# A change to a kernel

A Trainium2 kernel in raw Bass. Each change is traced through the code before it is run; then its result is given, and at the end why.

## The inputs

From the reference program:

~~~python
D_MODEL = 2048
BATCH = 1
SEQ = 256
DEPTH = 1
DEC_BATCH = 8
DEC_SEQ = 1
PAST_LEN = 2048
PAGE_SIZE = 128
A_HEADS = 12
A_HD = 64
A_W = A_HEADS * A_HD
BRANCHES = ((128, 1), (512, 4), (2048, 16))
MAX_WIN = max(w for w, _ in BRANCHES)
A_SCALE = A_HD ** -0.5
NUM_BUCKETS = 32
MAX_DISTANCE = MAX_WIN
POOL_WINDOWS = (2, 4, 8, 16)
POOL_G = len(POOL_WINDOWS)
POOL_W = D_MODEL - A_W
POOL_C = POOL_W // POOL_G
POOL_HIST = max(POOL_WINDOWS) - 1
IN_W = 3 * A_W + POOL_W
N_MEM = 256
X_HEADS = 4
X_HD = 128
X_W = X_HEADS * X_HD
X_SCALE = X_HD ** -0.5
N_GROUPS = 4
E_PER_GROUP = 8
N_EXPERTS = N_GROUPS * E_PER_GROUP
TOP_K = 2
D_EXPERT = 512
MOE_BLOCK = 128
EPS = 1e-6
kernel_name = "hymba_dilated_pool_hmoe_step"
~~~

The reference program's inputs, by name, type and shape:

~~~text
x_prompt: float32 [1, 256, 2048]
x_sample: float32 [8, 1, 2048]
cache_win_k: float32 [1, 8, 2048, 12, 64]
cache_win_v: float32 [1, 8, 2048, 12, 64]
state_pool: float32 [1, 8, 15, 1280]
cache_mem_k: float32 [1, 8, 256, 4, 128]
cache_mem_v: float32 [1, 8, 256, 4, 128]
mem_prompt: float32 [1, 256, 2048]
rel_bias: float32 [32, 12]
norm_mix_g: float32 [1, 2048]
w_in: float32 [1, 2048, 3584]
q_norm_g: float32 [1, 64]
k_norm_g: float32 [1, 64]
pool_w: float32 [1, 4, 320, 320]
pool_scale: float32 [1, 1280]
w_out: float32 [1, 2048, 2048]
norm_cross_g: float32 [1, 2048]
norm_mem_g: float32 [1, 2048]
w_cq: float32 [1, 2048, 512]
w_ck: float32 [1, 2048, 512]
w_cv: float32 [1, 2048, 512]
cq_norm_g: float32 [1, 128]
ck_norm_g: float32 [1, 128]
w_co: float32 [1, 512, 2048]
norm_ffn_g: float32 [1, 2048]
w_rg: float32 [1, 2048, 4]
b_rg: float32 [1, 4]
w_re: float32 [1, 2048, 32]
b_re: float32 [1, 32]
w_e_gate: float32 [1, 32, 2048, 512]
w_e_up: float32 [1, 32, 2048, 512]
w_e_down: float32 [1, 32, 512, 2048]
~~~

## The kernel

This version passes the check below. Parts that the changes do not touch are left out, as marked.

~~~python
from contextlib import ExitStack
import math
import numpy as np
import concourse.bass as bass
from concourse import mybir
F32 = mybir.dt.float32
I32 = mybir.dt.int32
U32 = mybir.dt.uint32
ALU = mybir.AluOpType
ACT = mybir.ActivationFunctionType
AX = mybir.AxisListType
P = 128
D = 2048
KT = D // P
SEQ = 256
PT = SEQ // P
NB = 8
TOK = SEQ + NB
TC = SEQ + 32
H, HD = 12, 64
AW = H * HD
# ... lines 22 to 27 left out
WB = 2048
NM = 256
XH, XD = 4, 128
XW = XH * XD
# ... lines 32 to 47 left out
def bias_columns(dist):
    dist = np.asarray(dist)
    out = np.zeros((NBUCKET + 1, len(dist)), np.float32)
    for c, d in enumerate(dist):
# ... lines 52 to 70 left out
def constants():
# ... lines 72 to 85 left out
    full = np.zeros((PG, SEQ, SEQ), np.float32)
    for g, w in enumerate(POOL_WINDOWS):
        for t in range(SEQ):
# ... lines 89 to 95 left out
    for g, w in enumerate(POOL_WINDOWS):
# ... lines 97 to 99 left out
    for i in range(4):
        for h in range(H):
            part("mask")[32 * i + h, h * HD:(h + 1) * HD] = 1.0
        for h in range(XH):
# ... lines 104 to 108 left out
def hybrid_decoder_layer(nc, a):
    with ExitStack() as ctx:
        def sem(name):
            return ctx.enter_context(nc.semaphore(name))
        def sb(name, shape, dt=F32):
            return ctx.enter_context(nc.sbuf_tensor(name, shape, dt))
        bias_dram = nc.dram_tensor("bias_rows", (H, 384), F32, kind="Internal").ap()
        xn_dram = nc.dram_tensor("moe_in", (4 * TOK, D // 4), F32, kind="Internal").ap()
        TABLE = 2 * P * -(-(NBLK + 1) * BLK // (2 * P))
        table = nc.dram_tensor("moe_table", (TABLE, 4), U32, kind="Internal").ap()
        ys_dram = nc.dram_tensor("moe_out", (NBLK * BLK, D), F32, kind="Internal").ap()
        ring = sb("ring", [P, 3, 8192])
# ... lines 121 to 128 stand in the diff
        s_in = sb("s_in", [P, 3, 2, P])
        psm = sb("psm", [P, 2, NDEC])
        moec = sb("moec", [P, 2 * NE + 3 + OVB + 12])
        quarters = sb("quarters", [P, 3, 4], U32)
        row_i = sb("row_i", [P, 1], U32)
        zero_i = sb("zero_i", [P, TABLE // P * 4], U32)
        poolsc = sb("poolsc", [P, 2, PG, NB])
        sel = sb("sel", [P, 4])
        gT = sb("gT", [P, 4, KT])
        gqk = sb("gqk", [P, 2, HD])
        gxx = sb("gxx", [P, 2, XD])
        psc = sb("psc", [P, PW // P])
        st = sb("st", [P, 152])
        slot_i = sb("slot_i", [P, 2, 3], U32)
        gates = sb("gates", [P, 2, 3])
        ov_i = sb("ov_i", [1, OVB + 1], I32)
        slot2 = ring[:, 2, :]
        mixT = slot2[:, 0:KT * TC].rearrange("p (k t) -> p k t", k=KT)
        hmT = slot2[:, 0:KT * NM].rearrange("p (k t) -> p k t", k=KT)
        AFTER_MIX = KT * TC
# ... lines 149 to 155 stand in the diff
        hankel = qkt_flat
        ohp = qkt_flat[:, 0:384]
        ohs = qkt_flat[:, 384:384 + NDEC]
        brow = qkt_flat[:, 768:768 + 384]
        sq = qkt_flat[:, 1536:1536 + 2 * AW]
        zf = z[:].rearrange("p t n -> p (t n)")
        CK, CV, IN0 = 0, 1, 2
        POOLW = IN0 + NCH
        WOUT = POOLW + 1
        CQ, CO = WOUT + 4, WOUT + 5
        pslot = ring[:, POOLW % 2, :]
# ... lines 167 to 174 left out
        h_flat = hT[:].rearrange("p k t -> p (k t)")
        kbuf, vbuf = ([r[:, lo:lo + 3 * AW].rearrange("p (t n) -> p t n", t=3) for r, lo in rs]
                      for rs in (((slot2, 0), (slot2, 3 * AW)), ((h_flat, 0), (h_flat, 3 * AW), (qkt_flat, 0))))
        norm_dump = h_flat[:, 0:D]
        mask = after_mix[:, 0:AW]
        masked = after_mix[:, AW:2 * AW]
        memr = zf[:, 0:2 * D].rearrange("p (t n) -> p t n", t=2)
        msq = zf[:, 2 * D:2 * D + XW]
        mk = z[:, 2, IN_W - 4 * XW:IN_W - 2 * XW].rearrange("p (t n) -> p t n", t=2)
        mv = z[:, 2, IN_W - 2 * XW:IN_W].rearrange("p (t n) -> p t n", t=2)
        xq = zf[:, 0:3 * XW].rearrange("p (t n) -> p t n", t=3)
        xqT = zf[:, 1536:1536 + XH * SEQ].rearrange("p (h t) -> p h t", h=XH)
        xsq = zf[:, 2560:2560 + XW]
        oT = slot2[:, 0:XH * TC].rearrange("p (h t) -> p h t", h=XH)
        xprb = slot2[:, 1152:2176].rearrange("p (b j) -> p b j", b=2)
# ... lines 190 to 195 stand in the diff
        M0 = 3 * D
        ffn_dump = zf[:, M0 + 900:M0 + 900 + D]
        wr = zf[:, M0:M0 + KT * 36].rearrange("p (k n) -> p k n", k=KT)
        b36 = zf[0:36, M0 + 576:M0 + 577]
        LT = zf[0:36, M0 + 580:M0 + 580 + TOK]
        rt = zf[:, M0 + 900:M0 + 900 + 1600]
        xe = zf[:, M0 + 2560:M0 + 3072]
        XT = zf[:, M0 + 3072:M0 + 3584].rearrange("p (j s) -> p j s", j=4)
# ... lines 204 to 210 stand in the diff
        w_landed = [sem("w_landed0"), sem("w_landed1")]
        v_filled, v_freed = sem("v_filled"), sem("v_freed")
        a_filled, a_freed = sem("a_filled"), sem("a_freed")
        dve_seq = sem("dve_seq")
        squared, mean_ready, root_ready, diag_ready = sem("squared"), sem("mean_ready"), sem("root_ready"), sem("diag_ready")
        zeros_ready, pads_ready = sem("zeros_ready"), sem("pads_ready")
        table_zeroed, xn_stored, row_i_landed = sem("table_zeroed"), sem("xn_stored"), sem("row_i_landed")
        block_known = sem("block_known")
        brow_stored, bias_landed = sem("brow_stored"), sem("bias_landed")
        qk_normed, mk_normed, xq_normed = sem("qk_normed"), sem("mk_normed"), sem("xq_normed")
        keys_stored, rows_stored, stored = sem("keys_stored"), sem("rows_stored"), sem("stored")
        copied = sem("copied")
        biased, exped, probs_ready = sem("biased"), sem("exped"), sem("probs_ready")
        poolc_landed, state_landed = sem("poolc_landed"), sem("state_landed")
        key_landed = [sem(f"key_landed{i}") for i in range(2)]
        val_landed = [sem(f"val_landed{i}") for i in range(3)]
        xkv_landed = [sem(f"xkv_landed{i}") for i in range(XKVB)]
        keys_used, vals_used = sem("keys_used"), sem("vals_used")
        s_biased, s_exped, s_probs = sem("s_biased"), sem("s_exped"), sem("s_probs")
        mask_landed = sem("mask_landed")
        mem_landed = [sem("mem_landed0"), sem("mem_landed1")]
        mem_stored, mv_landed = sem("mem_stored"), sem("mv_landed")
        router_landed = sem("router_landed")
        xn_ready, exp_in, exp_out = sem("xn_ready"), sem("exp_in"), sem("exp_out")
        pairs_ready, over_cols_ready = sem("pairs_ready"), sem("over_cols_ready")
        slots_ready, scattered = sem("slots_ready"), sem("scattered")
        xe_landed = sem("xe_landed")
        gu_landed, gu_used = [sem("gu_landed0"), sem("gu_landed1")], [sem("gu_used0"), sem("gu_used1")]
        dn_landed, dn1_landed, dn_used = sem("dn_landed"), sem("dn1_landed"), sem("dn_used")
        xt_filled, xt_ready = sem("xt_filled"), sem("xt_ready")
        gate_exp, hid_seq, hid_ready = sem("gate_exp"), sem("hid_seq"), sem("hid_ready")
        hidT_filled, hidT_ready = sem("hidT_filled"), sem("hidT_ready")
        y_ready, y_stored = sem("y_ready"), sem("y_stored")
        y_gathered = [sem(f"y_gathered{i}") for i in range(6)]
        x_final = sem("x_final")
        cdr = a["const"]
        def cc(name, p=P):
            lo, hi = CONST_AT[name]
            return cdr[0:p, lo:hi]
        def wk(i):
            return ring[:, i % 2, :].rearrange("p (k n) -> p k n", k=KT)
# ... lines 252 to 257 left out
        FLIPS = H * SEQ // 512
        A_MEM = 4
        A_QKT = A_MEM + 2 * NCH + 6
        A_ATT = A_QKT + 2 * H
        A_SEL = A_ATT + 2 + 10 + 2 + 1
        A_DEC = A_ATT + 2 + 20 + 2
        A_XQT = A_DEC + 2 + 2
        V_MK = 2 + 8 + 1
        V_PRE = V_MK + 1 + 12
        QUERIES = {4: (0, 1, 2), 5: (3, 4, 5), 6: (6, 7)}
        V_QUERY = {4: 2 * 2, 5: 2 * 5, 6: 2 * 8}
        V_IN = V_PRE + NCH + FLIPS + 2 * NB
        V_WOUT = V_IN + 2 + H + 4 + 12
        V_CQ = V_WOUT + 12 + 1
        V_XP = V_CQ + XH
# ... lines 273 to 278 stand in the diff
            elif i < POOLW:
                n = i - IN0
                eng.wait_ge(v_filled, V_PRE + n + 1 + (FLIPS if n > 1 else 0) + V_QUERY.get(n, 0))
            elif i == POOLW:
                eng.wait_ge(a_filled, A_DEC - 1)
            elif i < CQ:
                eng.wait_ge(v_filled, V_WOUT - 12 + 3 * (i - WOUT + 1))
            else:
                eng.wait_ge(v_filled, {CQ: V_CQ, CO: V_CO}[i])
# ... lines 288 to 297 left out
        def _(sp):
            def big(i):
                if i >= 2:
                    piece_used(sp, i - 2)
                done = w_landed[i % 2]
                if IN0 <= i < POOLW:
                    n = i - IN0
                    src = a["w_in"][0][:, 512 * n:512 * n + 512].rearrange("(p k) n -> p k n", k=KT)
# ... lines 306 to 314 left out
                elif WOUT <= i < CQ:
                    n = i - WOUT
                    src = a["w_out"][0][:, 512 * n:512 * n + 512].rearrange("(k p) n -> p k n", p=P)
                elif i < CO:
                    w = {CK: "w_ck", CV: "w_cv", CQ: "w_cq"}[i]
                    src = a[w][0].rearrange("(p k) n -> p k n", k=KT)
                else:
                    src = a["w_co"][0].rearrange("(k p) n -> p k n", p=P)
                    sp.dma_start(ring[:, i % 2, :].rearrange("p (k n) -> p k n", k=XH), src).then_inc(done, 16)
                    return
                sp.dma_start(wk(i), src).then_inc(done, 16)
            for t in range(2):
                sp.dma_start(memr[:, t], a["mem_prompt"][0, P * t:P * t + P]).then_inc(mem_landed[t], 16)
            for dst, src in ((ident[:], cc("ident")), (rb[0:NBUCKET], a["rel_bias"]),
# ... lines 329 to 331 left out
                sp.dma_start(dst, src).then_inc(const_landed, 16)
            sp.wait_ge(zeros_ready, 1)
            for i in range(4):
                sp.dma_start(rbs[0:NBUCKET, i, 0:H], a["rel_bias"]).then_inc(const_landed, 16)
            for i, g in enumerate(("norm_mix_g", "norm_mem_g", "norm_cross_g", "norm_ffn_g")):
                sp.dma_start(gT[:, i, :], a[g][0].rearrange("(p k) -> p k", k=KT)).then_inc(const_landed, 16)
            for i, g in enumerate(("q_norm_g", "k_norm_g")):
                sp.dma_start(gqk[:, i, :], a[g].to_broadcast([P, HD])).then_inc(const_landed, 16)
            for i, g in enumerate(("cq_norm_g", "ck_norm_g")):
# ... lines 341 to 344 left out
            sp.dma_start(x3[:, 0:2, :], a["x_prompt"][0].rearrange("(t p) n -> p t n", p=P)).then_inc(x_landed, 16)
            sp.wait_ge(zeros_ready, 2)
            sp.dma_start(x3[0:NB, 2, :], a["x_sample"][:, 0]).then_inc(x_landed, 16)
            big(1)
            sp.wait_ge(v_freed, 2)
            sp.dma_start(bias_dram[:, :], brow[0:H, :]).then_inc(brow_stored, 16)
            sp.wait_ge(brow_stored, 16)
            sp.dma_start(hankel.rearrange("p (h j) -> p h j", h=H),
                         bass.AP(tensor=bias_dram.tensor, offset=0, ap=[[1, P], [384, H], [1, SEQ]]))\
# ... lines 354 to 361 left out
            for dst, src in ((a["win_k_prompt"][0, 0].rearrange("(t p) h e -> p t (h e)", p=P), z[:, 0:2, AW:2 * AW]),
                             (a["win_k_sample"][0, :, WB - 1].rearrange("b h e -> b (h e)"), z[0:NB, 2, AW:2 * AW])):
                sp.dma_start(dst, src).then_inc(keys_stored, 16)
            for i in range(IN0 + 6, POOLW + 1):
                big(i)
            piece_used(sp, POOLW - 2)
            sp.dma_start(state[0:NB * HIST, :], a["state_pool"][0].rearrange("b s n -> (b s) n")).then_inc(state_landed, 16)
            sp.wait_ge(a_freed, A_MEM + 2 * NCH)
            sp.wait_ge(v_freed, V_IN)
            for dst, src in ((a["win_v_prompt"][0, 0].rearrange("(t p) h e -> p t (h e)", p=P), z[:, 0:2, 2 * AW:3 * AW]),
# ... lines 372 to 374 left out
                sp.dma_start(dst, src).then_inc(rows_stored, 16)
            sp.wait_ge(keys_stored, 2 * 16)
            sp.wait_ge(a_freed, A_QKT)
            sp.dma_start(poolc, cc("pool")).then_inc(poolc_landed, 16)
            sp.wait_ge(rows_stored, 4 * 16)
            for i in range(WOUT, CO + 1):
                big(i)
                if i == WOUT + 2:
                    sp.wait_ge(mem_stored, 2 * 16)
                    sp.dma_start(mv, a["mem_v_prompt"][0, 0].rearrange("(t p) h e -> p t (h e)", p=P)).then_inc(mv_landed, 16)
                    for w, lo, n in (("w_rg", 0, NG), ("w_re", NG, NE)):
# ... lines 386 to 418 stand in the diff
            n_over = sp.value_load(ov_i[0:1, OVB:OVB + 1], min_val=0, max_val=OVB)
            with sp.If(n_over > 0):
                with sp.Fori(NE, NBLK) as i:
                    expert_weights(i, sp.value_load(ov_i[0:1, bass.ds(i - NE, 1)], min_val=0, max_val=NE - 1))
            for t in range(3):
                sp.wait_ge(x_final, t + 1)
                if t < 2:
                    sp.dma_start(a["y_prompt"][0, t * P:(t + 1) * P, :], x3[:, t, :]).then_inc(stored, 16)
                else:
                    sp.dma_start(a["y_sample"][:, 0], x3[0:NB, 2, :]).then_inc(stored, 16)
# ... lines 429 to 434 left out
        def _(pool):
            pool.wait_ge(zeros_ready, 3)
            pool.dma_start(table.rearrange("(p r) c -> p (r c)", p=P), zero_i[:]).then_inc(table_zeroed, 16)
            def cache_copy(i):
                b, kv = i // 2, i % 2
                src = a[("cache_win_k", "cache_win_v")[kv]][0, b, 1:WB].rearrange("s h e -> (s h e)")
                dst = a[("win_k_sample", "win_v_sample")[kv]][0, b, 0:WB - 1].rearrange("s h e -> (s h e)")
                pool.dma_start(dst.rearrange("(p f) -> p f", p=96), src.rearrange("(p f) -> p f", p=96)).then_inc(copied, 16)
            for i in range(5):
                piece_used(pool, CK + i)
# ... lines 445 to 461 left out
            piece_used(pool, POOLW - 1)
            pool.wait_ge(a_freed, A_MEM + 2 * NCH)
            for b in range(NB):
                if b == 2:
                    for i in range(7, 9):
                        cache_copy(i)
                    pool.wait_ge(biased, H)
                    pool.dma_start(mask, cc("mask")).then_inc(mask_landed, 16)
                    pool.wait_ge(a_freed, A_ATT)
# ... lines 471 to 473 left out
            pool.dma_start(a["pool_sample"][0, :, 0:HIST - 1], a["state_pool"][0, :, 1:HIST]).then_inc(copied, 16)
            pool.wait_ge(a_freed, A_DEC)
            pool.dma_start(xmask, cc("xmask")).then_inc(mask_landed, 16)
            for i in range(9, 11):
                cache_copy(i)
            piece_used(pool, WOUT)
            for j in range(2 * NB):
# ... lines 481 to 487 stand in the diff
                        pool.wait_ge(keys_used, NB + j - XKVB + 1)
                    else:
                        pool.wait_ge(vals_used, j - XKVB + 1)
                c = a[("cache_mem_k", "cache_mem_v")[kv]][0, b].rearrange("(t p) h e -> p t (h e)", p=P)
                pool.dma_start(xkv[j % XKVB], c).then_inc(xkv_landed[j % XKVB], 16)
            pool.wait_ge(xn_ready, 2)
            pool.dma_start(xn_dram[0:4 * SEQ].rearrange("(t p c) n -> p t (c n)", t=2, c=4), xn[:, 0:2, :]).then_inc(xn_stored, 16)
            pool.wait_ge(xn_ready, 3)
            pool.dma_start(xn_dram[4 * SEQ:].rearrange("(p c) n -> p (c n)", c=4), xn[0:NB, 2, :]).then_inc(xn_stored, 16)
            pool.wait_ge(table_zeroed, 16)
            pool.wait_ge(slots_ready, 1)
            for s in range(2):
                for t in range(3):
                    n = P if t < 2 else NB
                    pool.indirect_dma_start(table[:, :], bass.IndirectOffsetOnAxis(ap=slot_i[0:n, s, t:t + 1], axis=0),
                                            quarters[0:n, t, :], None).then_inc(scattered, 16)
            pool.wait_ge(scattered, 6 * 16)
            pool.wait_ge(xn_stored, 2 * 16)
            def load_rows_of(block):
                with nc.allow_non_contiguous_dma(reason="128 numbers, one per partition"):
                    for c in range(4):
                        pool.dma_start(row_i[32 * c:32 * c + 32, :], table[block, c:c + 1]).then_inc(row_i_landed, 16)
            def block_rows(i):
                if not isinstance(i, int):
                    pool.wait_ge(xt_filled, i)
                pool.wait_ge(row_i_landed, 64 * (i + 1))
                pool.nop().then_inc(block_known, 1)
                pool.indirect_dma_start(xe, None, xn_dram[:, :], bass.IndirectOffsetOnAxis(ap=row_i[:, 0:1], axis=0))\
                    .then_inc(xe_landed, 16)
                pool.wait_ge(xe_landed, 16 * (i + 1))
                load_rows_of(slice(BLK, 2 * BLK) if isinstance(i, int) else bass.ds((i + 1) * BLK, BLK))
            def gather_results(blocks):
                pool.wait_ge(y_stored, 64 * blocks)
                pool.wait_ge(dn_used, blocks)
                for t in range(3):
                    for s in range(2):
                        n = P if t < 2 else NB
                        j = 2 * t + s
                        pool.indirect_dma_start(ring[0:n, j // 4, (j % 4) * D:(j % 4 + 1) * D], None,
                                                ys_dram[0:BLK * blocks, :],
                                                bass.IndirectOffsetOnAxis(ap=slot_i[0:n, s, t:t + 1], axis=0))\
# ... lines 529 to 541 left out
        def _(pe):
            nv = na = nd = 0
            mm = nc.tensor.matmul
# ... lines 545 to 550 left out
            def abank():
                nonlocal na
                if na >= 4:
                    pe.wait_ge(a_freed, na - 3)
                na += 1
                return AB[(na - 1) % 4]
            def all_emptied():
                pe.wait_ge(v_freed, nv)
                pe.wait_ge(a_freed, na)
            def norm_turn(rows, first, end):
# ... lines 561 to 563 left out
                for t in range(first, end):
                    cols = rows[:, t, :].rearrange("p (m k) -> p k m", k=KT)
                    for j in range(4):
                        bk = vbank()
                        for k in range(4):
                            last = mm(bk[:, P * k:P * k + P], cols[:, 4 * j + k, :], dg[:, t, :], start=True, stop=True)
                        last.then_inc(v_filled, 1)
            def project(xT, w, nk, tile, bk, filled):
                for k in range(nk):
                    last = mm(bk[:, :], xT[:, k, tile * P:tile * P + P], w[:, k, :], start=(k == 0), stop=(k == nk - 1))
                last.then_inc(filled, 1)
            def project_sample(xT, w, nk, bk, filled):
                for k in range(nk):
                    for c in range(4):
                        last = mm(bk[32 * c:32 * c + 32, 0:P], xT[:, k, SEQ:TC], w[:, k, P * c:P * c + P],
# ... lines 579 to 583 left out
            mm(bk[0:H, 0:384], rb[0:33], ohp[0:33, :], start=True, stop=True).then_inc(v_filled, 1)
            bk = vbank()
            mm(bk[:, 0:NDEC], rbs[0:33].rearrange("p i h -> p (i h)"), ohs[0:33, :], start=True, stop=True)\
# ... lines 587 to 589 left out
            for i in (CK, CV):
                piece_landed(pe, i)
                project(hmT, wk(i), KT, 0, abank(), a_filled)
                project(hmT, wk(i), KT, 1, vbank(), v_filled)
            norm_turn(x3, 0, 3)
# ... lines 595 to 603 left out
            def query_row(rows, lo, n, b):
                bk = vbank()
                mm(bk[:, 0:n], ident[:, b:b + 1].to_broadcast([P, P]), rows[:, 2, lo:lo + n], start=True, stop=True)\
                    .then_inc(v_filled, 1)
            for n in range(NCH):
# ... lines 609 to 618 left out
                project(hT, wk(i), KT, 0, abank(), a_filled)
                next_query()
                project_sample(hT, wk(i), KT, abank(), a_filled)
                next_query()
                project(hT, wk(i), KT, 1, vbank(), v_filled)
                next_query()
                if n == 1:
                    pe.wait_ge(bias_landed, 16)
                    for f in range(FLIPS):
                        mm(vbank()[:, :], flip, hankel[:, 512 * f:512 * f + 512], start=True, stop=True)\
                            .then_inc(v_filled, 1)
            def turn_scores(tiles, offs, base):
                pe.wait_ge(keys_used, NB * (base + 1))
                for hf in range(2):
                    bk = vbank()
                    for t, n in enumerate(tiles):
                        last = nc.tensor.transpose(bk[:, offs[t]:offs[t] + n], s_in[0:n, t, hf, :], ident[0:n, 0:n])
                    last.then_inc(v_filled, 1)
            def turn_probs(tiles, offs, base):
                for hf in range(2):
                    pe.wait_ge(s_probs, 2 * base + hf + 1)
                    bk = abank()
                    for t, n in enumerate(tiles):
# ... lines 642 to 645 left out
            for s in range(2):
                for pair in range(0, H // 2, 2):
# ... lines 648 to 668 left out
            def score_win(h):
                r = slice(64 * (h % 2), 64 * (h % 2) + 64)
                bk = vbank()
                mm(bk[:, 0:P], qkT[r, 0, h // 2, 0:P], qkT[r, 1, h // 2, 0:P], start=True, stop=True)
                mm(bk[:, P:3 * P], qkT[r, 0, h // 2, P:SEQ], qkT[r, 1, h // 2, :], start=True, stop=True)\
# ... lines 674 to 680 left out
            def value_win(h):
                pe.wait_ge(a_freed, turned[h])
# ... lines 683 to 685 left out
                mm(bk[r, 0:SEQ], z[:, 0, v], prT[:, h % 2, 0:SEQ], start=True, stop=False)
                mm(bk[r, P:SEQ], z[:, 1, v], prT[:, h % 2, SEQ:3 * P], start=False, stop=True).then_inc(a_filled, 1)
            attend(H, score_win, turn_win, value_win)
            def pool_channels(c):
                bk = abank()
                parts = [(c // 2, (c % 2) * P, P, 0)] if c < 8 else [(2 * (c - 8) + o, 2 * P, 64, 64 * o) for o in range(2)]
                for g, lo, n, r in parts:
# ... lines 693 to 695 left out
                    mm(bk[o, 0:SEQ], z[:, 0, u], poolA[:, g, :], start=True, stop=False)
                    mm(bk[o, P:SEQ], z[:, 1, u], poolB[:, g, :], start=False, stop=True)
                    mm(bk[o, SEQ:TOK], state[0:NB * HIST, us], poolsc[0:NB * HIST, 0, g, :], start=True, stop=False)
                    last = mm(bk[o, SEQ:TOK], z[0:NB, 2, u], poolsc[0:NB, 1, g, :], start=False, stop=True)
                last.then_inc(a_filled, 1)
            def pool_map(kt):
                bk = abank()
                lo = kt * P
                while lo < kt * P + P:
# ... lines 705 to 708 left out
                    for c in range(3):
# ... lines 710 to 714 left out
                        last = mm(bk[o, 0:TOK], w, x, start=(c == 0), stop=(c == 2))
                    lo += n
                last.then_inc(a_filled, 1)
            def values_of(b, tiles, widths, buf, banks):
                i, hf = b % 4, b // 4
                for bk, (lo, n) in zip(banks, widths):
                    for t, k in enumerate(tiles):
                        last = mm(bk[32 * i:32 * i + 32, 0:n], s_in[0:k, t, hf, 32 * i:32 * i + 32],
# ... lines 723 to 727 left out
            def own_heads(masked_rows, ktiles):
                pe.wait_ge(v_freed, nv)
                bk = abank()
                for k in range(ktiles):
                    last = mm(bk[:, 4 * k:4 * k + 4], masked_rows[:, P * k:P * k + P], sel[:], start=True, stop=True)
# ... lines 733 to 741 left out
            pe.wait_ge(a_freed, A_ATT + 2)
            for b in range(NB):
# ... lines 744 to 750 left out
                if b == 3:
                    pe.wait_ge(a_freed, na)
# ... lines 753 to 755 left out
                if b == 3:
                    own_heads(masked, H // 2)
            own_heads(masked, H // 2)
            all_emptied()
            for i in range(WOUT, WOUT + 4):
                piece_landed(pe, i)
                project(mixT, wk(i), KT, 0, vbank(), v_filled)
                project(mixT, wk(i), KT, 1, vbank(), v_filled)
                project_sample(mixT, wk(i), KT, vbank(), v_filled)
            norm_turn(x3, 0, 3)
            all_emptied()
            piece_landed(pe, CQ)
            project(hT, wk(CQ), KT, 0, abank(), a_filled)
            project_sample(hT, wk(CQ), KT, abank(), a_filled)
            project(hT, wk(CQ), KT, 1, vbank(), v_filled)
# ... lines 771 to 779 left out
            def score_mem(h):
                bk = vbank()
                for t in range(2):
                    last = mm(bk[:, NM * t:NM * t + NM], xqT[:, h, P * t:P * t + P], mkT[:, h, :], start=True, stop=True)
                last.then_inc(v_filled, 1)
            def turn_mem(h):
                bk = abank()
                for m in range(2):
                    for t in range(2):
                        last = nc.tensor.transpose(bk[:, SEQ * m + P * t:SEQ * m + P * t + P],
                                                   xprb[:, h % 2, NM * t + P * m:NM * t + P * m + P], ident[:])
                last.then_inc(a_filled, 1)
                turned[h] = na
            def value_mem(h):
                if h == 0:
                    pe.wait_ge(mv_landed, 16)
                pe.wait_ge(a_freed, turned[h])
                bk = abank()
                for m in range(2):
                    last = mm(bk[:, 0:SEQ], mv[:, m, XD * h:XD * h + XD], xprT[:, h % 2, SEQ * m:SEQ * m + SEQ],
                              start=(m == 0), stop=(m == 1))
                last.then_inc(a_filled, 1)
            attend(XH, score_mem, turn_mem, value_mem)
            pe.wait_ge(a_freed, na)
            piece_landed(pe, CO)
            wo = ring[:, CO % 2, :].rearrange("p (k n) -> p k n", k=XH)
            for n in range(4):
                for t in range(2):
                    project(oT, wo[:, :, 512 * n:512 * n + 512], XH, t, vbank(), v_filled)
                    query_row(xq, 0, XW, 2 * n + t)
            turn_scores((P, P), (0, P), 1)
            norm_turn(x3, 0, 2)
            turn_probs((P, P), (0, P), 1)
            pe.wait_ge(a_freed, na)
            for b in range(NB):
# ... lines 815 to 818 left out
                if b % 4 == 3:
                    own_heads(xmasked, XH)
            all_emptied()
            for n in range(4):
                project_sample(oT, wo[:, :, 512 * n:512 * n + 512], XH, vbank(), v_filled)
            norm_turn(x3, 2, 3)
# ... lines 825 to 827 left out
            for k in range(KT):
                last = mm(bk[0:36, 0:TOK], wr[:, k, :], hT[:, k, 0:TOK], start=(k == 0), stop=(k == KT - 1))
# ... lines 830 to 839 left out
            mm(bk[:, 0:128], ones, before, start=True, stop=False)
            mm(bk[:, 0:96], tri[:], pairs, start=False, stop=True).then_inc(v_filled, 1)
            pe.wait_ge(over_cols_ready, 1)
            bk = vbank()
            mm(bk[:, 0:NE], ones[0:NE, :], rt[0:NE, 224:256], start=True, stop=True).then_inc(v_filled, 1)
            all_emptied()
            def expert(i):
                first = isinstance(i, int) and i == 0
                pe.wait_ge(xe_landed, 16 * (i + 1))
                if not first:
                    pe.wait_ge(xt_ready, i)
                for j in range(4):
                    last = nc.tensor.transpose(pb[0][:, P * j:P * j + P], xe[:, P * j:P * j + P], ident[:])
                last.then_inc(xt_filled, 1)
                pe.wait_ge(xt_ready, i + 1)
                if not first:
                    pe.wait_ge(hid_ready, i)
# ... lines 857 to 867 stand in the diff
                    pe.wait_ge(hidT_ready, i)
                nc.tensor.transpose(pb[2][:, 0:P], hid, ident[:]).then_inc(hidT_filled, 1)
                pe.wait_ge(hidT_ready, i + 1)
                if not first:
                    pe.wait_ge(y_ready, i)
                w = [slot2[:, D * f:D * f + D] for f in range(4)]
                if first:
                    pe.wait_ge(dn_landed, 16)
                elif isinstance(i, int):
                    pe.wait_ge(dn1_landed, 2 * 16)
                    w = [down1[f // 2][:, f % 2] for f in range(4)]
                else:
                    pe.wait_ge(dn_landed, 16 * i)
                for f in range(4):
                    for c in range(4):
                        last = mm(pb[3][32 * c:32 * c + 32, :], aT[:, 32 * f:32 * f + 32], w[f][:, 512 * c:512 * c + 512],
                                  start=(f == 0), stop=(f == 3))
                last.then_inc(dn_used, 1)
# ... lines 886 to 894 left out
        def _(act):
            na = nroot = nsq = 0
# ... lines 897 to 901 left out
            def freed(ins):
                ins.then_inc(a_freed, 1)
            def norm_squares(rows, tiles, dump, col, landed=()):
                nonlocal nroot, nsq
                for t in range(tiles):
                    if t:
                        act.wait_ge(squared, nsq)
                    if landed:
                        act.wait_ge(landed[t], 16)
                    nsq += 1
                    nc.scalar.activation(dump, rows[:, t, :], ACT.Square, accum_out=st[:, col + t:col + t + 1])\
                        .then_inc(squared, 1)
                roots(st[:, col + 3:col + 3 + tiles], st[:, col + 6:col + 6 + tiles])
            def roots(src, dst):
# ... lines 916 to 918 left out
                nc.scalar.activation(dst, src, ACT.Sqrt).then_inc(root_ready, 1)
            def head_squares(rows, t, n, width, dump, heads):
                nonlocal nsq
                nsq += 1
                nc.scalar.activation(dump[0:n, 0:width], rows[0:n, t, 0:width], ACT.Square).then_inc(squared, 1)
# ... lines 924 to 930 left out
            act.wait_ge(squared, nsq)
            norm_squares(x3, 3, norm_dump, 0)
            freed(nc.scalar.copy(mk[:, 0, :], filled()[:, :]))
            act.wait_ge(a_freed, na)
            act.wait_ge(v_freed, V_MK)
            for t in range(2):
                if t:
                    act.wait_ge(mk_normed, t)
                head_squares(mk, t, P, XW, msq, XH)
            freed(nc.scalar.copy(mv[:, 0, :], filled()[:, :]))
            for pair in range(2):
                freed(nc.scalar.copy(mkT[:, 2 * pair:2 * pair + 2, :].rearrange("p j t -> p (j t)"), filled()[:, :]))
            for n in range(NCH):
                if n == 3:
                    act.wait_ge(a_freed, na)
                    act.wait_ge(v_freed, V_PRE + 3 + FLIPS)
                    for t in range(3):
                        if t:
                            act.wait_ge(qk_normed, t)
                        head_squares(z, t, P if t < 2 else NB, 2 * AW, sq, 2 * H)
# ... lines 951 to 954 left out
            for s in range(2):
                for pair in range(0, H // 2, 2):
                    freed(nc.scalar.copy(qkT[:, s, pair:pair + 2, :].rearrange("p j t -> p (j t)"), filled()[:, :]))
# ... lines 958 to 964 left out
            def attend(nh, parts, probs, turn, value):
                nonlocal heads_done
                for s in range(nh + 2):
                    if s < nh:
# ... lines 969 to 971 left out
                        for j, (lo, hi) in enumerate(parts):
# ... lines 973 to 980 left out
            def value_win(h):
                r = slice(64 * (h % 2), 64 * (h % 2) + 64)
                freed(nc.scalar.copy(mixT[r, h // 2, 0:SEQ], filled()[r, 0:SEQ]))
            attend(H, ((0, P), (P, 3 * P)), prb, lambda h: freed(nc.scalar.copy(prT[:, h % 2, :], filled()[:, 0:384])),
# ... lines 985 to 989 left out
            def probs_back(tiles):
                for hf in range(2):
                    bk = filled()
                    for t, n in enumerate(tiles):
                        last = nc.scalar.copy(s_in[0:n, t, hf, :], bk[0:n, P * t:P * t + P])
                    freed(last)
            def sample_out(dst, kts, hf):
                bk = filled()
                freed(nc.scalar.copy(dst[:, 0:kts, SEQ + 4 * hf:SEQ + 4 * hf + 4],
                                     bk[:, 0:4 * kts].rearrange("p (k b) -> p k b", b=4)))
            probs_back(DEC_ROWS)
            for c in range(10):
                pool_channels(c)
            for kt in range(10):
                pool_map(kt)
                if kt == 1:
                    sample_out(mixT, H // 2, 0)
# ... lines 1007 to 1016 stand in the diff
                chunk_squares(n, range(3))
            roots(st[:, 3:6], st[:, 6:9])
            freed(nc.scalar.copy(xq[:, 0, :], filled()[:, :]))
            sample_rows(xq, filled(), 0)
            act.wait_ge(a_freed, na)
            for done, t in enumerate((0, 2, 1)):
                if done:
# ... lines 1024 to 1026 left out
                head_squares(xq, t, P if t < 2 else NB, XW, xsq, XH)
# ... lines 1028 to 1030 left out
            attend(XH, ((0, NM), (NM, 2 * NM)), xprb, lambda h: freed(nc.scalar.copy(xprT[:, h % 2, :], filled()[:, :])),
                   lambda h: freed(nc.scalar.copy(oT[:, h, 0:SEQ], filled()[:, 0:SEQ])))
            for n in range(4):
                act.wait_ge(v_freed, V_XP + 4 * n + 3)
                chunk_squares(n, range(2))
            sample_exps(1, NM)
            roots(st[:, 3:5], st[:, 6:8])
            probs_back((P, P))
            for hf in range(2):
                sample_out(oT, XH, hf)
            for n in range(4):
# ... lines 1042 to 1047 stand in the diff
            nc.scalar.activation(rt[:, 1312:1315], rt[:, 1312:1315], ACT.Exp).then_inc(exp_out, 1)
            def expert(i):
                first = isinstance(i, int)
                act.wait_ge(gu_used[1], i + 1)
                nc.scalar.activation(ge, pb[1][:, 0:P], ACT.Exp, scale=-1.0).then_inc(gate_exp, 1)
                act.wait_ge(hidT_filled, i + 1)
                nc.scalar.copy(aT, pb[2][:, 0:P]).then_inc(hidT_ready, 1)
                act.wait_ge(dn_used, i + 1)
                if not first:
                    act.wait_ge(y_stored, 64 * i)
                nc.scalar.copy(yo, pb[3][:, :]).then_inc(y_ready, 1)
                act.wait_ge(y_ready, i + 1)
                rows = ys_dram[0:BLK] if first else ys_dram[bass.ds(i * BLK, BLK)]
# ... lines 1061 to 1070 left out
        def _(dve):
            nv = nseq = nroot = nsq = 0
# ... lines 1073 to 1089 left out
            def norm_scales(first, end, col=0, chunks=1):
                nonlocal nsq
                nsq += (end - first) * chunks
                dve.wait_ge(squared, nsq)
                if chunks > 1:
                    link(V.tensor_reduce(st[:, first:end], st[:, 12 + 4 * first:12 + 4 * end].rearrange("p (t n) -> p t n", n=4),
                                         AX.X, ALU.add))
                mean_root(*(st[:, col + c + first:col + c + end] for c in (0, 3, 6, 9)), D)
                for t in range(first, end):
                    last = V.tensor_scalar(dg[:, t, :], ident[:], st[:, col + 9 + t:col + 10 + t], None, ALU.mult)
                last.then_inc(diag_ready, 1)
            def norm_rows(first, end, gain, dst):
                for t in range(first, end):
                    for j in range(4):
                        n = P if t < 2 else 32
                        src = filled()[:, :].rearrange("p (k m) -> p k m", k=4)[:, :, 0:n]
                        V.tensor_tensor(dst[:, 4 * j:4 * j + 4, P * t:P * t + n], src,
                                        gT[:, gain, 4 * j:4 * j + 4].unsqueeze(2).to_broadcast([P, 4, n]), ALU.mult)\
                            .then_inc(v_freed, 1)
            def head_norm(rows, t, n, heads, width, squares, gain, done):
                nonlocal nsq
                nsq += 1
                dve.wait_ge(squared, nsq)
# ... lines 1113 to 1117 left out
                gs = [gain[0:n, g, :].unsqueeze(1) for g in (range(2) if heads == 2 * H else done[1])]
                per = heads // len(gs)
                for i, g in enumerate(gs):
# ... lines 1121 to 1123 left out
            def sample_scores(buf, b, tiles, widths, heads_of, width):
                hf, i = b // 4, b % 4
                rows = buf[b % len(buf)]
                for (lo, n) in widths:
                    src = rows[:, :, lo:lo + n]
                    V.tensor_tensor(src, src, filled()[:, 0:n].unsqueeze(1).to_broadcast([P, tiles, n]), ALU.mult)\
# ... lines 1130 to 1151 left out
            V.memset(x3[:, 2, :], 0.0).then_inc(zeros_ready, 1)
# ... lines 1153 to 1159 left out
            V.tensor_copy(brow[0:H, :], filled()[0:H, 0:384]).then_inc(v_freed, 1)
# ... lines 1161 to 1166 left out
            assert nv == V_MK
            dve.wait_ge(v_freed, nv)
            for t in range(2):
                head_norm(mk, t, P, XH, XD, msq, gxx, (mk_normed, (1,)))
            V.tensor_copy(mv[:, 1, :], filled()[:, :]).then_inc(v_freed, 1)
            dve.wait_ge(v_freed, nv)
            dve.wait_ge(a_freed, 2)
            dve.nop().then_inc(mk_normed, 1)
            norm_rows(0, 3, 0, hT)
            assert nv == V_PRE
            piece_used(dve, CV)
            V.memset(kbuf[0][96:P, 1:3], 0.0)
            V.memset(kbuf[1][96:P, 1:3], 0.0).then_inc(pads_ready, 1)
            for i in range(NCH):
                queries = iter(QUERIES.get(i, ()))
                def next_scores():
                    for b in queries:
                        key_ready(dve, b)
                        sample_scores(kbuf, b, 3, ((0, 512), (512, 256)), H, HD)
# ... lines 1186 to 1192 left out
                if i == 2:
                    dve.wait_ge(v_freed, nv)
                    dve.wait_ge(a_freed, A_MEM + 2 * 3)
                    for t in range(3):
                        head_norm(z, t, P if t < 2 else NB, 2 * H, HD, sq, gqk, (qk_normed, None))
            assert nv == V_IN
# ... lines 1199 to 1203 left out
            def attend(nh, parts, probs, enter, a_before):
                nonlocal heads_done
                for s in range(nh + 1):
                    if s < nh:
                        bk = filled()
                        if s >= 2:
                            dve.wait_ge(a_freed, a_before + turn_job(s - 2) + 1)
# ... lines 1211 to 1213 left out
                        for j, (lo, hi) in enumerate(parts):
# ... lines 1215 to 1217 left out
                    if s >= 1:
# ... lines 1219 to 1225 left out
                        for j, (lo, hi) in enumerate(parts):
# ... lines 1227 to 1229 left out
            def enter_win(h, bk):
                V.scalar_tensor_tensor(out=prb[:, h % 2, 0:P], in0=bk[:, 0:P], scalar=HD ** -0.5, in1=bias[:, h, P:SEQ],
# ... lines 1232 to 1235 left out
            dve.wait_ge(a_freed, A_QKT)
            attend(H, ((0, P), (P, 3 * P)), prb, enter_win, A_QKT)
            def sample_mask(widths, out, m, a_before):
                for hf in range(2):
                    if hf:
                        dve.wait_ge(a_freed, a_before + 1)
# ... lines 1242 to 1246 left out
            def add_prompt(n, t):
                c = slice(512 * n, 512 * n + 512)
                V.tensor_tensor(x3[:, t, c], filled()[:, :], x3[:, t, c], ALU.add).then_inc(v_freed, 1)
# ... lines 1250 to 1387 left out
            def expert(i):
                first = isinstance(i, int)
                dve.wait_ge(xt_filled, i + 1)
                if not first:
                    dve.wait_ge(gu_used[1], i)
# ... lines 1393 to 1400 left out
                V.tensor_tensor(gd, pb[1][:, 0:P], gr, ALU.mult).then_inc(hid_seq, 1)
                dve.wait_ge(hid_seq, 3 * i + 3)
                V.tensor_tensor(hid, pb[1][:, P:2 * P], gd, ALU.mult).then_inc(hid_ready, 1)
# ... lines 1404 to 1444 left out
~~~

## The check

Each version is built for the chip and then run in the instruction-level simulator with its race detector on. The run must end, and the outputs must be finite and agree with the reference within bounds. A version can fail by a data race, a semaphore race, a deadlock, NaN or inf, wrong values, a read of memory that it has not written, or a refusal by the build. The simulator fills memory that was never written with NaN and refuses most reads of bytes that still belong to an earlier tile.

## Change 1, to the kernel above

~~~diff
--- before.py
+++ after.py
@@ -121,8 +121,9 @@
         x3 = sb("x3", [P, 3, D])
         hT = sb("hT", [P, KT, TC])
         z = sb("z", [P, 3, IN_W])
-        mkT = sb("mkT", [P, XH, NM])
-        qkT = sb("qkT", [P, 2, H // 2, SEQ])
+        qkm = sb("qkm", [P, 4096])
+        mkT = qkm[:, H * SEQ:].rearrange("p (h m) -> p h m", h=XH)
+        qkT = qkm[:, 0:H * SEQ].rearrange("p (a h t) -> p a h t", a=2, h=H // 2)
         ident = sb("ident", [P, P])
         tri = sb("tri", [P, P])
         dg = sb("dg", [P, 3, P])
@@ -149,7 +150,7 @@
         bias = slot2[:, AFTER_MIX:AFTER_MIX + H * SEQ].rearrange("p (h j) -> p h j", h=H)
         bias_flat = after_mix = slot2[:, AFTER_MIX:AFTER_MIX + H * SEQ]
         biasS = slot2[:, AFTER_MIX + H * SEQ:AFTER_MIX + H * SEQ + NDEC]
-        qkt_flat = qkT[:].rearrange("p a h t -> p (a h t)")
+        qkt_flat = qkm[:, 0:H * SEQ]
         rb = psm[:, 0, 0:H]
         rbs = psm[:, 0, 16:144].rearrange("p (i h) -> p i h", i=4)
         flip = slot2[:, 8192 - P:8192]
@@ -190,6 +191,7 @@
         xprT = slot2[:, 2176:3200].rearrange("p (b j) -> p b j", b=2)
         xkv = [zf[:, lo:lo + 2 * XW].rearrange("p (t n) -> p t n", t=2) for lo in (3072, 4096, 5120, 7168, 8192)]
         XKVB = len(xkv)
+        chunk_dump = after_mix[:, 1536:2048]
         xmask = after_mix[:, 2048:2560]
         xmasked = after_mix[:, 2560:3072]
         xn = zf[:, 0:3 * D].rearrange("p (t n) -> p t n", t=3)
@@ -204,7 +206,8 @@
         ge, gd, gr, hid, aT = (zf[:, M0 + 3584 + 128 * i:M0 + 3712 + 128 * i] for i in range(5))
         yo = rt[:, 0:512]
         ones = ge
-        down1 = [r.rearrange("p (k n) -> p k n", k=2) for r in (h_flat[:, 0:4096], zf[:, 0:4096])]
+        down1 = [r.rearrange("p (k n) -> p k n", k=2) for r in (qkm[:, :], h_flat[:, 0:4096])]
+        gate1 = zf[:, 0:4096].rearrange("p (k n) -> p k n", k=8)
         pb = [ctx.enter_context(nc.psum_tensor(f"pb{i}", [P, 512], F32)) for i in range(8)]
         VB, AB = pb[0:4], pb[4:8]
         const_landed, x_landed = sem("const_landed"), sem("x_landed")
@@ -273,6 +276,7 @@
         V_XR = V_XP + 8 + NB + 2 + 8
         V_CO = V_XR + 2 + 4
         N_CONST = 22
+        N_SQUARED = 2 + 3 + 2 + 3 + 3 + 12 + 12
         def piece_used(eng, i):
             if i < IN0:
                 eng.wait_ge(v_filled, V_MK + i)
@@ -386,33 +390,41 @@
                         sp.dma_start(wr[:, :, lo:lo + n], a[w][0].rearrange("(p k) n -> p k n", k=KT)).then_inc(router_landed, 16)
                     for w, lo, n in (("b_rg", 0, NG), ("b_re", NG, NE)):
                         sp.dma_start(b36[lo:lo + n, :], a[w][0].rearrange("(n o) -> n o", o=1)).then_inc(router_landed, 16)
-            def expert_weights(i, e):
-                first = isinstance(i, int) and i == 0
-                if isinstance(i, int) and i == 1:
-                    w = a["w_e_down"][0][e].rearrange("(k p) n -> p k n", p=P)
-                    sp.wait_ge(v_freed, V_CO + 4 + 1)
-                    sp.dma_start(down1[0], w[:, 0:2]).then_inc(dn1_landed, 16)
-                    sp.wait_ge(xn_stored, 2 * 16)
-                    sp.dma_start(down1[1], w[:, 2:4]).then_inc(dn1_landed, 16)
-                for half in range(2):
-                    if first:
-                        piece_used(sp, CQ + half)
-                    else:
-                        sp.wait_ge(gu_used[half], i)
-                    for m, w in enumerate(("w_e_gate", "w_e_up")):
-                        src = a[w][0][e] if isinstance(i, int) else a[w][0][bass.ds(e, 1)].rearrange("o k n -> (o k) n")
-                        sp.dma_start(ring[:, half, 4096 * m:4096 * m + 4096].rearrange("p (k n) -> p k n", k=8),
-                                     src.rearrange("(p k) n -> p k n", k=KT)[:, 8 * half:8 * half + 8, :])\
-                            .then_inc(gu_landed[half], 16)
-                if isinstance(i, int) and i == 1:
-                    return
-                if not first:
-                    sp.wait_ge(dn_used, i)
-                src = a["w_e_down"][0][e] if first else a["w_e_down"][0][bass.ds(e, 1)].rearrange("o k n -> (o k) n")
+            def gate_up(i, e, half, ms=(0, 1)):
+                for m in ms:
+                    w = a[("w_e_gate", "w_e_up")[m]][0]
+                    src = w[e] if isinstance(i, int) else w[bass.ds(e, 1)].rearrange("o k n -> (o k) n")
+                    sp.dma_start(ring[:, half, 4096 * m:4096 * m + 4096].rearrange("p (k n) -> p k n", k=8),
+                                 src.rearrange("(p k) n -> p k n", k=KT)[:, 8 * half:8 * half + 8, :])\
+                        .then_inc(gu_landed[half], 16)
+            def down(i, e):
+                src = a["w_e_down"][0][e] if isinstance(i, int) else a["w_e_down"][0][bass.ds(e, 1)].rearrange("o k n -> (o k) n")
                 sp.dma_start(slot2.rearrange("p (k n) -> p k n", k=4), src.rearrange("(k p) n -> p k n", p=P))\
                     .then_inc(dn_landed, 16)
-            expert_weights(0, 0)
-            expert_weights(1, 1)
+            def expert_weights(i, e):
+                for half in range(2):
+                    sp.wait_ge(gu_used[half], i)
+                    gate_up(i, e, half)
+                sp.wait_ge(dn_used, i)
+                down(i, e)
+            w1 = a["w_e_down"][0][1].rearrange("(k p) n -> p k n", p=P)
+            piece_used(sp, CQ)
+            gate_up(0, 0, 0)
+            sp.wait_ge(a_freed, A_XQT + 2 * XH)
+            sp.dma_start(down1[0], w1[:, 0:2]).then_inc(dn1_landed, 16)
+            piece_used(sp, CO)
+            gate_up(0, 0, 1)
+            sp.wait_ge(squared, N_SQUARED)
+            down(0, 0)
+            sp.wait_ge(xn_stored, 16)
+            sp.wait_ge(gu_landed[0], 32)
+            sp.dma_start(gate1, a["w_e_gate"][0][1].rearrange("(p k) n -> p k n", k=KT)[:, 0:8, :]).then_inc(gu_landed[0], 16)
+            sp.wait_ge(v_freed, V_CO + 4 + 1)
+            sp.dma_start(down1[1], w1[:, 2:4]).then_inc(dn1_landed, 16)
+            sp.wait_ge(gu_used[0], 1)
+            gate_up(1, 1, 0, (1,))
+            sp.wait_ge(gu_used[1], 1)
+            gate_up(1, 1, 1)
             with sp.Fori(2, NE) as i:
                 expert_weights(i, i)
             sp.wait_ge(slots_ready, 1)
@@ -481,7 +493,7 @@
                 kv, b = j // NB, j % NB
                 if j == XKVB:
                     for i in range(11, 16):
-                        piece_used(pool, WOUT + min(i - 11, 3))
+                        piece_used(pool, WOUT + (1, 2, 3, 3, 4)[i - 11])
                         cache_copy(i)
                 if j >= XKVB:
                     if j - XKVB < NB:
@@ -857,11 +869,18 @@
                 for half in range(2):
                     pe.wait_ge(gu_landed[half], 32 * (i + 1))
                     w = ring[:, half, :].rearrange("p (m k n) -> p m k n", m=2, k=8)
+                    block1 = isinstance(i, int) and i == 1 and half == 0
                     for k8 in range(8):
                         k = 8 * half + k8
                         for c in range(4):
-                            last = mm(pb[1][32 * c:32 * c + 32, 0:256], XT[:, k % 4, 32 * (k // 4):32 * (k // 4) + 32],
-                                      w[:, :, k8, P * c:P * c + P], start=(k == 0), stop=(k == KT - 1))
+                            x = XT[:, k % 4, 32 * (k // 4):32 * (k // 4) + 32]
+                            if block1:
+                                for m, wm in enumerate((gate1[:, k8], w[:, 1, k8])):
+                                    last = mm(pb[1][32 * c:32 * c + 32, P * m:P * m + P], x, wm[:, P * c:P * c + P],
+                                              start=(k == 0), stop=(k == KT - 1))
+                            else:
+                                last = mm(pb[1][32 * c:32 * c + 32, 0:256], x, w[:, :, k8, P * c:P * c + P],
+                                          start=(k == 0), stop=(k == KT - 1))
                     last.then_inc(gu_used[half], 1)
                 pe.wait_ge(hid_ready, i + 1)
                 if not first:
@@ -1007,10 +1026,10 @@
             sample_out(mixT, H // 2, 1)
             def chunk_squares(n, tiles):
                 nonlocal nsq
-                act.wait_ge(squared, nsq)
                 for t in tiles:
+                    act.wait_ge(squared, nsq)
                     nsq += 1
-                    nc.scalar.activation(qkt_flat[:, 512 * t:512 * t + 512], x3[:, t, 512 * n:512 * n + 512], ACT.Square,
+                    nc.scalar.activation(chunk_dump, x3[:, t, 512 * n:512 * n + 512], ACT.Square,
                                          accum_out=st[:, 12 + 4 * t + n:13 + 4 * t + n]).then_inc(squared, 1)
             for n in range(4):
                 act.wait_ge(v_freed, V_WOUT - 12 + 3 * (n + 1))
@@ -1042,6 +1061,7 @@
                 act.wait_ge(v_freed, V_XR + 2 + n + 1)
                 chunk_squares(n, range(2, 3))
             roots(st[:, 5:6], st[:, 8:9])
+            assert nsq == N_SQUARED
             act.wait_ge(exp_in, 1)
             nc.scalar.activation(rt[:, 1300:1312], rt[:, 1300:1312], ACT.Exp).then_inc(exp_out, 1)
             act.wait_ge(exp_in, 2)
~~~

### Trace

1. Hunks in order.
   - `qkm` [P,4096] replaces `mkT` and `qkT`, and `qkt_flat` becomes its first 3072 columns.
   - `chunk_dump` is `after_mix[:, 1536:2048]`.
   - `down1` becomes `qkm` and `h_flat[:, 0:4096]`; `gate1` is `zf[:, 0:4096]`.
   - `N_SQUARED` is a new constant.
   - SP's weight loading is reordered over `gu_landed`, `dn_landed`, `dn1_landed`, `xn_stored`, `squared` and `a_freed`.
   - Pool's cache copies 11, 12, 13 and 15 get other `piece_used` waits.
   - PE's block 1, half 0 splits each 256-wide matmul into two 128-wide ones in `pb[1]`.
   - ACT's `chunk_squares` waits per tile and writes one dump; an assert is added.

2. `qkm`: H*SEQ = 12*256 = 3072 and XH*NM = 4*256 = 1024, which sum to 4096. Old total: 1024 + 3072 floats. SBUF does not grow. The rearranges give [P,4,256] and [P,2,6,256], the old shapes.

3. `chunk_dump`: AFTER_MIX = 16*288 = 4608, so the dump is slot2 columns 6144..6655. Do its neighbours overlap? `mask` is 0..767 of `after_mix`, `masked` 768..1535, `xmask` 2048..2559, `xmasked` 2560..3071. `mixT`, `oT`, `xprb` and `xprT` all end at or below slot2 column 4608. The earlier owner is `bias`, heads 6 and 7, read by DVE in `enter_win`. ACT's first chunk follows `act.wait_ge(v_freed, V_WOUT - 12 + 3 * (n + 1))`, behind those reads in DVE's FIFO. Three tiles now share one dump, but `act.wait_ge(squared, nsq)` stands before each square and closes the write-after-write.

4. `N_SQUARED` = 2+3+2+3+3+12+12 = 37. The calls give: memory rows 2, x3 3, mk 2, z 3, chunks 4*3 = 12, xq 3, then 4*2 + 4*1 = 12. Sum 37; the assert holds. SP's `down(0, 0)` overwrites all of slot2 after `piece_used(sp, CO)` and `sp.wait_ge(squared, N_SQUARED)`. The first covers PE's reads of `oT` and `xmasked`, the second covers ACT's last dump.

5. `down1[0]` = `qkm`. Last printed reader: `score_mem`, `mkT[:, h, :]`. SP waits `a_freed` at A_XQT + 2*XH = A_XQT + 8, one turn and one value copy for each of four heads. PE issued every `score_mem` before the last `value_mem`, and matmuls complete in order. `vbuf`'s third buffer and `sq` belong to the earlier window phase. The hidden DVE lines are not judged.

6. `down1[1]` = `h_flat`: SP keeps `v_freed, V_CO + 4 + 1`, the wait that previously guarded this same area for `down1[0]`.

7. Ring halves: NCH = 3584/512 = 7, POOLW = 9, WOUT = 10, CQ = 14, CO = 15. Half 0 waits for CQ (slot 0) and half 1 for CO (slot 1). Does the new `a_freed` wait before CO form a cycle? `big(CO)`, `mv` and the router loads are issued earlier on SP, and the attention needs nothing later from it. No cycle.

8. `gu_landed[0]`: block 0 brings 32. SP waits for 32 before `gate1`, so its 16 cannot stand in for block 0. The up half brings another 16, making 64 = 32*(1+1), which PE awaits. Half 1 also gets 32 + 32. For i = 2, `gu_used[0]` ≥ 2 and `gu_used[1]` ≥ 2 precede the overwrites, and the down load waits `dn_used` ≥ 2. Counts agree.

9. `gate1` overwrites zf 0..4095, the source of Pool's first xn store. SP waits only `xn_stored, 16`. Pool issues that store after `xn_ready` 2 and the second after `xn_ready` 3, both on `xn_stored`, with no completion wait between them. Can the second store's increments help meet 16? By the Trainium skill's DMA page, two DMAs in flight on one semaphore can fill each other's count, and one queue does not order completion. Nothing printed makes `xn_ready` 3 depend on SP passing this wait. This is a real weakness (semaphore race, with a data race behind it), but it needs the two stores to be in flight together; the first may land long before the sample row is normalised.

10. Pool's waits: copies 11..15 now use WOUT + 1, 2, 3, 3, 4, the last being CQ. PE's CQ projection does not use the `xkv` loads behind that wait, so no deadlock arises.

11. PE, block 1, half 0. Operands are legal: `x` is [P,32], `wm` is 128 columns, and the output is 32 partitions by 128 fp32 in one bank. Run k8 = 0, c = 0, where k = 0:
   - m = 0: `pb[1][0:32, 0:128]`, start=True. It clears the bits of bank 1 in quadrant 0, writes gate term k = 0 and sets columns 0..127.
   - m = 1: `pb[1][0:32, 128:256]`, start=True because `start=(k == 0)` ignores m. The zero region is the whole 2 KiB bank in quadrant 0, so the bits of columns 0..127 are cleared too. The data stays.
   
   The same happens for c = 1, 2, 3 in quadrants 1..3.

12. Next trip, k = 1, c = 0, m = 0: start=False on columns 0..127 with clear bits. By the Trainium skill's PSUM page, such a matmul overwrites instead of adding. Gate term k = 0 is lost. m = 1 finds its bits set and adds correctly. Middle trip k = 4 adds to both halves. Last trip k = 15 is in half 1, uses the 256-wide form with start=False, and adds to both. Gate therefore holds terms 1..15 and up holds 0..15.

13. Does another line restore term 0? No matmul repeats k = 0, and ACT and DVE read `pb[1][:, 0:P]` directly in `ge` and `gd`. The old 256-wide matmul had a single start per quadrant. The `pool_channels` groups put a second start in a bank only after the first group is finished, so they do not show that interleaving is harmless.

14. Size: one of 16 terms, 128 of 2048 model channels, is missing from every gate value of expert 1's first block. That is about a quarter of the typical size of a gate pre-activation. It passes through the activation and the down projection into every token routed there. All values stay finite.

15. Ranking: by the PSUM page's rule, the lost gate term does not depend on the schedule. The partial `xn_stored` wait depends on overlapping stores and on how the detector treats one queue, so it is second. The forecast is wrong values in the outputs, from the second start flag in the same bank and quadrant.

Verdict before the run: it gives wrong values (chance of passing: 7 in 100).

### Result

The version failed with a semaphore race.

~~~text
SemaphoreRace: Pool (I-393) increments semaphore 116:xn_stored from 16 to 32 and is not ordered after SP (I-152)'s wait for it >= 16, which can be met by Pool (I-391) (incremented it to 16) and also by this update: on hardware the wait may pass after either.
~~~

## Trying a fix

Step 9 found the race: Pool I-391 raises `xn_stored` to 16, I-393 to 32, unordered after SP I-152's wait. Pool must await 16 before its second store, preserving SP's early `gate1` load. Steps 11 and 12 found another fault: only m = 0 may start the bank.

~~~diff
--- before.py
+++ after.py
@@ -506,4 +506,5 @@
             pool.dma_start(xn_dram[0:4 * SEQ].rearrange("(t p c) n -> p t (c n)", t=2, c=4), xn[:, 0:2, :]).then_inc(xn_stored, 16)
             pool.wait_ge(xn_ready, 3)
+            pool.wait_ge(xn_stored, 16)
             pool.dma_start(xn_dram[4 * SEQ:].rearrange("(p c) n -> p (c n)", c=4), xn[0:NB, 2, :]).then_inc(xn_stored, 16)
             pool.wait_ge(table_zeroed, 16)
@@ -878,5 +879,5 @@
                                 for m, wm in enumerate((gate1[:, k8], w[:, 1, k8])):
                                     last = mm(pb[1][32 * c:32 * c + 32, P * m:P * m + P], x, wm[:, P * c:P * c + P],
-                                              start=(k == 0), stop=(k == KT - 1))
+                                              start=(k == 0 and m == 0), stop=(k == KT - 1))
                             else:
                                 last = mm(pb[1][32 * c:32 * c + 32, 0:256], x, w[:, :, k8, P * c:P * c + P],
~~~

The second store's increments now follow the first 16, so they cannot help meet SP's wait; the total stays 32. The first store needs nothing from SP's later lines, so no cycle arises. In each quadrant m = 0 clears the bank, m = 1 overwrites its clear columns, and both halves then accumulate. The main risk is a fault in left-out readers of `qkm` or `xn` that the first message hid. Chance of passing: 85 in 100.

The patched version passed the check.

The run confirms that the race is gone and the outputs agree; the patched version was not run on a chip. Neither hunk was tested alone, so the start-flag hunk is not proven by itself. The patch cures both faults and keeps the early `gate1` load, but gives up the overlap of Pool's two stores. "Pool must await 16" is too strong: a semaphore of its own for each store would also close the race.

## Why change 1 failed

A wait for a count is safe from an increment that it did not count if that increment is ordered after the wait, or after the increments that the wait counted. The first half follows the message; the second is how the race detector judges. The removed code waited for `xn_stored, 2 * 16`, the full total of both stores, which no partial count can meet. In the patched version the second store comes after the counted 16.

The second fault has its own rule, from the Trainium skill's PSUM page: a start clears the written bits of the whole bank in its quadrant. While two groups are open there at once, only the first matmul issued may carry it; a start after the earlier group is finished does no harm.

The result on a chip could be wrong. The Trainium skill's DMA page says that two DMAs in flight on one semaphore can fill each other's count, and that one queue does not order completion. `gate1` could then overwrite rows that the first store is still reading. The harm is possible, not certain, and was not run on a chip.

The trace in hindsight. Step 9 found the pair and the rule, then discounted it: "it needs the two stores to be in flight together; the first may land long before". Step 15 ranked it below the lost gate term. Both let the timing of the stores lower the race's rank, though step 15 left open how the detector treats one queue. The check judges by order, so the report does not depend on when the stores land. Step 9 had already set down the missing path. The race is also met before block 1's matmuls could spoil an output.

The second fault, steps 11 to 13, stands on the PSUM rule. Its effect was not run, since the race stopped the first run. The patched version does not have it: `start=(k == 0 and m == 0)` leaves a single start per quadrant, and m = 1 overwrites its clear columns at k = 0. The other recounted numbers, such as 37 squares and 64 on `gu_landed[0]`, hold.

To carry over. When a wait asks for less than the full total of the increments on its semaphore, look, for each increment that it does not count, for a line that orders it after that wait, or after the increments that the wait counts. If neither exists and the wait can also be met by that increment in place of a counted one, rank the semaphore race as certain under the checker, however far apart the increments seem in time.
